# A change to a kernel

A Trainium2 kernel in Tile. Each change is traced through the code before it is run; then its result is given, and at the end why.

## The inputs

From the reference program:

~~~python
D_MODEL = 1024
BATCH = 1
SEQ = 512
DEPTH = 2
GRID_W = 64
CTX_LEN = 256
N_MIXERS = 4
Q_BLOCK = 128
ROPE_THETA = 10000.0
NORM_EPS = 1e-6
CONV_WIDTH = 31
CONV_PAD = CONV_WIDTH // 2
GQA_HEADS = 16
GQA_KV_HEADS = 4
GQA_GROUP = GQA_HEADS // GQA_KV_HEADS
GQA_HEAD_DIM = D_MODEL // GQA_HEADS
POOL_WINDOWS = (2, 4, 8, 16)
POOL_GROUP = D_MODEL // len(POOL_WINDOWS)
MLA_HEADS = 16
MLA_NOPE = 64
MLA_ROPE = 32
MLA_V = 64
MLA_QK = MLA_NOPE + MLA_ROPE
MLA_Q_LORA = 768
MLA_KV_LORA = 256
D_FF = 4 * D_MODEL
N_CONV = (DEPTH + 3) // N_MIXERS
N_GQA = (DEPTH + 2) // N_MIXERS
N_POOL = (DEPTH + 1) // N_MIXERS
N_MLA = DEPTH // N_MIXERS
DEPTH_2 = 1
EPS = 1e-6
CHUNK = 128
GM_GROUPS = 8
GM_GROUP_DIM = 64
GM_WIDTH = GM_GROUPS * GM_GROUP_DIM
WINDOW = 128
Q_HEADS = 8
KV_HEADS = 2
Q_PER_KV = Q_HEADS // KV_HEADS
HEAD_DIM = 64
ATTN_WIDTH = Q_HEADS * HEAD_DIM
KV_WIDTH = KV_HEADS * HEAD_DIM
REL_BUCKETS = 32
REL_MAX_EXACT = REL_BUCKETS // 2
REL_MAX_DIST = 128
TOP_K = 2
def setup_inputs(seed=0):
    out = dict(first_inputs(seed))
    for name, value in second_inputs(seed + 1).items():
        if name != "x":
            out[name + "_2"] = value
    return out
def setup_inputs(seed=0):
    import zlib
    import numpy as np
    out = dict(_drawn_inputs(seed))
    spreads = {}
    factors = {'ctx': 2.958,
     'norm1_g': 3.973,
     'conv_b_dw': 4.95,
     'conv_ln_g': 2.813,
     'conv_ln_b': 4.475,
     'gqa_q_norm': 8.0,
     'gqa_k_norm': 8.0,
     'attn_norm_g_2': 3.785,
     'gm_v_norm_g_2': 6.774,
     'gm_b_spatial_2': 4.823,
     'attn_sinks_2': 45.508,
     'ffn_norm_g_2': 3.121,
     'router_group_b_2': 4.605,
     'router_expert_b_2': 21.621}
    for name, (base, spread) in spreads.items():
        noise = np.random.default_rng([zlib.crc32(name.encode()), seed]).standard_normal(out[name].shape)
        drawn = base * np.exp(spread * noise) if base else spread * noise
        out[name] = __import__('jax').numpy.asarray(drawn.astype(out[name].dtype))
    for name, factor in factors.items():
        out[name] = (out[name] * factor).astype(out[name].dtype)
    return out
~~~

## The kernel

This version passes the check below. Parts that the changes do not touch are left out, as marked.

~~~python
import math
from contextlib import ExitStack
import numpy as np
import concourse.bass as bass
import concourse.tile as tile
from concourse import mybir
from concourse._compat import with_exitstack
F32 = mybir.dt.float32
R = mybir.dt.float32r
I32 = mybir.dt.int32
AF = mybir.ActivationFunctionType
ALU = mybir.AluOpType
AX = mybir.AxisListType
PSUM = bass.MemoryType.PSUM
DRAM = bass.MemoryType.DRAM
P = 128
D = 1024
KD = 8
L = 512
C = 256
T = L + C
NE = 16
EPS = 1e-6
ALLS = ((0, L, 0), (L, C, 1))
LATS = ((0, L, 0),)
# ... lines 26 to 32 stand in the diff
CPW = _o
def shape_constants():
    f = np.float32
    a = np.zeros((P, CPW), f)
    def put(n, v):
        a[:, CP[n][0]:CP[n][1]] = v
    put("ident", np.eye(P))
    put("flip", np.eye(P)[::-1])
    put("tri", np.triu(np.ones((P, P)), 1))
    put("ones", 1.0)
    b = np.zeros((P, 2))
    b[:64, 0] = 1
    b[64:, 1] = 1
    put("bones", b)
    s = np.zeros((P, 2))
    s[0::32, 0] = 1
    s[1::32, 1] = 1
    put("sel", s)
    put("eid", np.arange(16.0)[None])
# ... lines 52 to 58 stand in the diff
    rope = np.zeros((P, 2 * L + P), f)
    for p in range(P):
        d = p % 64
        ang = (row if d < 32 else col) * inv[d % 16]
        first = d % 32 < 16
        rope[p, :L] = np.cos(ang)
        rope[p, L:2 * L] = np.sin(ang) * (-1 if first else 1)
        rope[p + 16 if first else p - 16, 2 * L + p] = 1.0
    dist = np.arange(128)
    nf = np.maximum(dist, 1).astype(f)
    large = 16 + (np.log(nf / f(16)) / f(math.log(8.0)) * f(16)).astype(np.int32)
    bucket = np.where(dist < 16, dist, np.minimum(large, 31))
    rel = np.zeros((32, 768), f)
    for u in range(384):
        dd = 255 - u
        if 0 <= dd < 128:
            rel[bucket[dd], u] = 1.0
# ... lines 76 to 79 left out
def tile_kernel(ctx, tc, W, cst_d, rope_d, rel_d, out, dbg=None, stop=None):
    nc = tc.nc
    V, A, PE, G, SP = nc.vector, nc.scalar, nc.tensor, nc.gpsimd, nc.sync
    def scope():
        return ctx.enter_context(ExitStack())
    def pool(es, name, **kw):
        return es.enter_context(tc.tile_pool(name=name, bufs=1, **kw))
    const = pool(ctx, "const")
    dram = pool(ctx, "dram", space=DRAM)
    wpool = pool(ctx, "wpool")
    tmp = pool(ctx, "tmp")
    ps_state = {}
    def psum_cfg(nbig, nsmall):
        if ps_state:
            ps_state["es"].close()
        es = scope()
        ps_state.update(es=es, pool=pool(es, f"psum{nbig}{nsmall}", space=PSUM), big=nbig, small=nsmall)
    def big(name):
        return ps_state["pool"].tile([P, 1024], F32, name=name, tag="big", bufs=ps_state["big"])
    def small(name):
        return ps_state["pool"].tile([P, 512], F32, name=name, tag="small", bufs=ps_state["small"])
    def dump(name, ap):
        if dbg is not None and name in dbg:
            SP.dma_start(dbg[name], ap)
    psum_cfg(2, 4)
    cst = const.tile([P, CPW], F32, name="cst")
    A.dma_start(cst, cst_d)
    def cc(n):
        return cst[:, CP[n][0]:CP[n][1]]
    ident, ones = cc("ident"), cc("ones")
    stream = []
# ... lines 111 to 128 stand in the diff
        o = 0
        for a in srcs:
            SP.dma_start(t[:, o:o + a.shape[1], :], a)
            o += a.shape[1]
        raws[i] = t
        st["raw"] += 1
    def emit_split():
        i = st["split"]
        while st["raw"] <= i:
            emit_raw()
        _, sp, ring = stream[i]
        r = raws.pop(i)
        if sp:
            k, n = r.shape[1], r.shape[2]
            b = ring is not None and ring % 3 == 2
            pl, tg, nb = (extra["ring"], "2", 1) if b else (wpool, "", 2)
            h = pl.tile([P, k, n], R, name=f"wh{i}", tag="wh" + tg, bufs=nb)
            l = pl.tile([P, k, n], R, name=f"wl{i}", tag="wl" + tg, bufs=nb)
            A.copy(h, r)
            V.tensor_sub(l, r, h)
            splits[i] = (h, l)
        else:
            splits[i] = r
        st["split"] += 1
    def pump():
        i = st["use"]
        while st["split"] <= min(i + st["ahead"], len(stream) - 1):
            if stream[st["split"]][2] is not None and "ring" not in extra:
# ... lines 157 to 163 stand in the diff
        pump()
        i = st["use"]
        st["use"] += 1
        return splits.pop(i)
    wmod = W["w_mod"]
    def push_mod(l, b):
        for h in range(2):
            push(kview(wmod[l, h * 512:(h + 1) * 512, b * 512:(b + 1) * 512]), split=False)
    for b in (2, 3, 0, 1):
# ... lines 173 to 175 left out
    pw1 = W["conv_w_pw1"][0]
    mi = 0
    def push_pw1(j):
        for o in (D, 0):
# ... lines 180 to 189 left out
    for jj in range(4):
        push(kview(W["conv_w_pw2"][0][:, jj * 256:jj * 256 + 256]))
    def push_mlp(l):
        for fb in range(8):
            for j in range(2):
                c0 = fb * 512 + j * 256
                push(kview(W["w_ff1"][l][:, c0:c0 + 256]))
            for j in range(2):
                push(kview(W["w_ff2"][l][fb * 512:(fb + 1) * 512, j * 512:j * 512 + 512]))
    push_mlp(0)
    wqkv = W["gqa_w_qkv"][0]
    for c0 in (1024, 1280, 0, 256, 512, 768):
        push(kview(wqkv[:, c0:c0 + 256]))
    for jj in range(4):
        push(kview(W["gqa_w_o"][0][:, jj * 256:jj * 256 + 256]))
    push_mlp(1)
    win = W["w_in_2"][0]
    for c0 in (1536, 1024, 1280, 512, 768, 0, 256):
        push(kview(win[:, c0:c0 + 256]))
    wpa, wpb = W["w_proj_a_2"][0], W["w_proj_b_2"][0]
# ... lines 210 to 213 left out
    for j in range(4):
        push(kview(W["w_out_2"][0][:, j * 256:j * 256 + 256]))
    q = 0
    for e in range(NE + 1):
        if e < NE:
            for nm in ("expert_w_gate_2", "expert_w_up_2"):
                for kk in range(2):
                    push(kview(W[nm][0, e][kk * 512:(kk + 1) * 512, :]), ring=q)
                    q += 1
        if e:
            for h in range(2):
                push(kview(W["expert_w_down_2"][0, e - 1][:, h * 512:(h + 1) * 512]), ring=q)
                q += 1
    def rsqrt(v, n, pl, nm):
        y = pl.tile([P, n], F32, name=nm + "_y", tag=nm + "_y", bufs=1)
        q = pl.tile([P, n], F32, name=nm + "_q", tag=nm + "_q", bufs=1)
        V.tensor_scalar(y.bitcast(I32), v.bitcast(I32), -0.5, 1597463007.0, ALU.mult, ALU.add)
        for _ in range(3):
            V.tensor_mul(q, y, y)
            V.scalar_tensor_tensor(q, q, -0.5, v, ALU.mult, ALU.mult)
            V.scalar_tensor_tensor(y, q, 1.5, y, ALU.add, ALU.mult)
        return y
    def chunk_stats(ps, src, k, nt):
        for t in range(nt):
            c = k * nt + t
            PE.matmul(ps[:, c:c + 1], src[:, t * P:(t + 1) * P], ones[:, 0:1], start=True, stop=True)
    def stats_mean(ps, nt, nm, eps):
        m = tmp.tile([P, nt], F32, name=nm, tag="stm", bufs=2)
        V.tensor_reduce(m, ps[:, :KD * nt].rearrange("p (k t) -> p t k", k=KD), axis=AX.X, op=ALU.add)
        v = tmp.tile([P, nt], F32, name=nm + "v", tag="stv", bufs=2)
        V.tensor_scalar(v, m, 1.0 / D, eps, ALU.mult, ALU.add)
        return v
    def bcast(ps, v, nt):
        for t in range(nt):
            PE.matmul(ps[:, t * P:(t + 1) * P], v[:, t:t + 1].to_broadcast([P, P]), ident, start=True, stop=True)
    PASSES = ((0, 0), (0, 1), (1, 0))
    def mm_run(groups, nk=KD, tail=0, mid=None, kouter=False):
        def one(k, ps, w, mc, pieces, w0):
            for i, (a, b) in enumerate(PASSES):
# ... lines 253 to 279 left out
    rp = pool(rp_es, "resid", side="right")
    ctx_es = scope()
    cp_ = pool(ctx_es, "ctxp", side="right")
    X = [rp.tile([P, KD, L], F32, name="xT"), cp_.tile([P, KD, C], F32, name="xc")]
# ... lines 284 to 286 left out
    extra["mod"] = pool(mod_es, "modp", side="right")
    rows = sp.tile([88, P], F32, name="rows")
    PV = {}
    for i, (n, a) in enumerate((("c", W["c"][0]), ("cctx", W["c_ctx"]), ("n10", W["norm1_g"][0]), ("n11", W["norm1_g"][1]),
                                ("n20", W["norm2_g"][0]), ("n21", W["norm2_g"][1]), ("cb", W["conv_b_dw"][0]),
                                ("lg", W["conv_ln_g"][0]), ("lb", W["conv_ln_b"][0]), ("an", W["attn_norm_g_2"][0]),
                                ("fn", W["ffn_norm_g_2"][0]))):
# ... lines 294 to 296 left out
    A.dma_start(brows, W["b_mod"].rearrange("l (j p) -> (l j) p", p=P))
    xin = sp.tile([P, 6, D], F32, name="xin")
    for t in range(4):
        A.dma_start(xin[:, t, :], W["x"][0, t * P:(t + 1) * P, :])
    for t in range(2):
        A.dma_start(xin[:, 4 + t, :], W["ctx"][0, t * P:(t + 1) * P, :])
    wdw = sp.tile([31, D], F32, name="wdw")
    A.dma_start(wdw, W["conv_w_dw"][0])
# ... lines 305 to 308 left out
    ps = small("pps")
    PE.transpose(ps[:, 0:88], rows, ident[:88, :88])
    V.tensor_copy(pv, ps[:, 0:88])
    cs = const.tile([P, KD, 32], F32, name="cs")
    G.memset(cs, 0.0)
    A.activation(cs[:, :, 0:2], pv[:, 0:16].rearrange("p (s k) -> p k s", s=2), AF.Silu)
    ps = small("pps1")
    PE.transpose(ps[:, 0:96], brows, ident[:96, :96])
# ... lines 317 to 321 left out
        ps = small(f"gv{l}_{b}")
# ... lines 323 to 344 left out
    def square_stats(ps, k, segs, nm):
        nt = sum(s[1] for s in segs) // P
        sq = tmp.tile([P, T], F32, name=f"sq{nm}{k}", tag="sq", bufs=2)
# ... lines 348 to 358 left out
    ps = small("pps2")
# ... lines 360 to 370 left out
    def new_u(nm, segs, where=None):
# ... lines 372 to 401 left out
    def conv_mm(j):
# ... lines 403 to 405 left out
        pg, pa = big(f"pg{j}"), big(f"pa{j}")
# ... lines 407 to 460 left out
    for k in range(KD):
        sq = tmp.tile([P, T], F32, name=f"lsq{k}", tag="sq", bufs=2)
# ... lines 463 to 470 left out
    pr = big("lnrs")
# ... lines 472 to 477 left out
            V.scalar_tensor_tensor(t, t, pvk("lg", k), pr[:, o:o + w], ALU.mult, ALU.mult)
# ... lines 479 to 481 left out
    class Prep:
        def __init__(self, nm, segs, gain, shift, where=None):
# ... lines 484 to 487 left out
            if shift is not None:
                l, j = shift
                for o, w, s in segs:
                    src = modT[:, l, :, j * 8:j * 8 + 8].rearrange("p s k -> p k s")
                    if s == 0:
                        src = src[:, :, 0:1].to_broadcast([P, KD, 2])
# ... lines 494 to 518 left out
    def modprep(l, j, g, segs, nm, where=None):
# ... lines 520 to 539 left out
    def mlp(l, cur, segs, nm, make_next):
# ... lines 541 to 544 left out
        with tc.tile_pool(name="mlp" + nm, bufs=1) as mp:
# ... lines 546 to 629 left out
    with tc.tile_pool(name="gkv", bufs=1) as qp:
# ... lines 631 to 646 left out
        for m in range(2):
# ... lines 648 to 650 left out
            sq = tmp.tile([P, T], F32, name=f"ksq{m}", tag="sq", bufs=2)
# ... lines 652 to 656 left out
        for m in range(2):
            pb = big(f"vp{m}")
            mm_run([(pb, w, m * P, uj, 0)])
            kg, sq = kn[m]
# ... lines 661 to 692 left out
    with tc.tile_pool(name="gqp", bufs=1) as qp:
# ... lines 694 to 704 left out
        for m in range(8):
# ... lines 706 to 718 left out
            sq = tmp.tile([P, L], F32, name=f"qsq{m}", tag="sq", bufs=2)
# ... lines 720 to 728 left out
    with tc.tile_pool(name="attn", bufs=1) as ap_:
        units = [(m, t, u) for m in range(8) for t in range(4) for u in range(2)]
        P_, PT, PO = {}, {}, {}
        def scores(i):
            m, t, u = units[i]
            hd, kv = 2 * m + u, m // 2
# ... lines 735 to 750 left out
        def transp(i):
            p, _ = P_.pop(i)
            pt = ap_.tile([P, 6, P], F32, name=f"pt{i}", tag="pt", bufs=4)
            for g in range(2):
                tp = small(f"tp{i}{g}")
# ... lines 756 to 809 left out
    with tc.tile_pool(name="swa", bufs=1) as bq:
# ... lines 811 to 816 left out
        ps = small("relps")
# ... lines 818 to 867 left out
        wt = {}
        def cover(i):
            if i < 8:
                if i % 4 == 0:
                    wt["v"] = weights()
                t, hf = i % 4, i // 4
# ... lines 874 to 878 left out
                A.activation(vn[:, t, hf * 256:(hf + 1) * 256], ps[:, :256], AF.Gelu_apprx_tanh, scale=nx.rc[:, t:t + 1])
            else:
                f = i - 8
                if f % 2 == 0:
                    wt["u"] = weights()
                ps = small(f"u2{f}")
                mm_run([(ps, wt["u"], (f % 2) * P, lat(nx.u), 0)])
# ... lines 886 to 889 left out
        def s_scores(i):
            kv, n = units[i]
            s0 = 0 if n else P
            hs = slice(kv * 4, kv * 4 + 4)
            pbk = bq.tile([P, 4, 256], F32, name=f"sw{i}", tag="sw", bufs=3)
            sm = bq.tile([P, 4, 4], F32, name=f"ssm{i}", tag="ssm", bufs=3)
            pb = big(f"sp{i}")
            k0 = (n - 1) * P + s0
            for u in range(4):
                for j, kk in enumerate((k2h, k2l)):
# ... lines 900 to 902 left out
            V.scalar_tensor_tensor(pbk, pb.rearrange("p (u s) -> p u s", u=4)[:, :, s0:], asc[:, n:n + 1],
                                   bias[:, hs, s0:], ALU.mult, ALU.add)
            V.tensor_reduce(sm[:, 0, :], pbk, axis=AX.X, op=ALU.max)
# ... lines 906 to 909 left out
            for u in range(4):
                A.activation(pbk[:, u, :], pbk[:, u, :], AF.Exp, bias=sm[:, 1, u:u + 1], accum_out=sm[:, 3, u:u + 1])
            SB[i] = (pbk, sm)
        def s_norm(i):
            pbk, sm = SB[i]
            V.tensor_add(sm[:, 3, :], sm[:, 3, :], sm[:, 2, :])
            V.reciprocal(sm[:, 2, :], sm[:, 3, :])
            V.tensor_tensor(pbk, pbk, sm[:, 2, :, None].to_broadcast([P, 4, pbk.shape[-1]]), op=ALU.mult)
        def s_transp(i):
            kv, n = units[i]
            pbk, _ = SB.pop(i)
            pt = bq.tile([P, 2, 4, P], F32, name=f"spt{i}", tag="spt", bufs=2)
            tp = big(f"stp{i}")
            js = (0, 1) if n else (1,)
            for j in js:
                c = j - js[0]
                for u in range(4):
                    PE.transpose(tp[:, j * 512 + u * P:j * 512 + (u + 1) * P], pbk[:, u, c * P:(c + 1) * P], ident)
            j0 = js[0]
            A.copy(pt[:, j0:].rearrange("p a b q -> p (a b q)"), tp[:, j0 * 512:])
            SPT[i] = (pt, js)
        def s_values(i):
            kv, n = units[i]
            pt, js = SPT.pop(i)
            po = small(f"spo{i}")
# ... lines 935 to 956 left out
    A.dma_start(gv, W["gm_v_norm_g_2"].to_broadcast([P, 512]))
    wsl = bq.tile([P, 8, P], F32, name="wsl")
    A.dma_start(wsl, W["gm_w_spatial_2"][0].rearrange("g t s -> t g s"))
    bsb = bq.tile([P, 4, P], F32, name="bsb")
    gb = W["gm_b_spatial_2"][0].rearrange("(f u) t -> u f t", u=2)
    for u in range(2):
        A.dma_start(bsb[u * 64:(u + 1) * 64], gb[u:u + 1].to_broadcast([64, 4, P]))
    G.affine_select(wsl, wsl, [[0, 8], [-1, P]], ALU.is_ge, 0.0, base=0, channel_multiplier=1)
    wsT = bq.tile([P, 8, P], F32, name="wsT")
    at = [atb.tile([P, 4, L], R, name=n) for n in ("ath", "atl")]
    bt = [atb.tile([P, 4, L], R, name=n) for n in ("bth", "btl")]
    gsg = {}
    def gate(j):
        for g in range(2):
            w = weights()
            pb = big(f"gt{g}{j}")
            mm_run([(pb, w, i * P, lat(nx.u, i * 512), 0) for i in range(2)])
            t = atb.tile([P, 1024], F32, name=f"sg{g}{j}", tag=f"sg{g}", bufs=1)
            V.tensor_tensor(half(t), half(pb), nx.rs[:, None, :L].to_broadcast([P, 2, L]), op=ALU.mult)
            A.activation(t, t, AF.Sigmoid)
            gsg[g] = t
    def merge(j):
        w = weights()
        for g, src in enumerate((at, bt)):
            pb = big(f"pj{g}{j}")
            mm_run([(pb, w, i * P, [(i * 512, cols(src, 0, L))], 4 * g) for i in range(2)], nk=4)
            V.tensor_mul(gsg[g], pb, gsg[g])
        V.tensor_add(gsg[0], gsg[0], gsg[1])
        dst = [a[:, 2 * j:2 * j + 2, :].rearrange("p a b -> p (a b)") for a in mt2]
        A.copy(dst[0], gsg[0])
        V.tensor_sub(dst[1], gsg[0], dst[0])
# ... lines 988 to 990 left out
    pb = big("wsp")
    for g in range(8):
        PE.transpose(pb[:, g * P:(g + 1) * P], wsl[:, g, :], ident)
    A.copy(wsT.rearrange("p g t -> p (g t)"), pb)
# ... lines 995 to 997 left out
    V.tensor_scalar(vv, bag[:, :, 1], EPS, None, ALU.add)
    vr = rsqrt(vv, 4, bq, "vr")
    for t in range(4):
        V.tensor_scalar(vn[:, t, :], vn[:, t, :], bag[:, t, 0:1], vr[:, t:t + 1], ALU.subtract, ALU.mult)
        V.tensor_mul(vn[:, t, :], vn[:, t, :], gv)
    gate(0)
    for fc in range(4):
        ps = small(f"sv{fc}")
# ... lines 1006 to 1011 left out
        V.tensor_tensor(sv.rearrange("p (c t) -> p c t", c=4), ps.rearrange("p (c t) -> p c t", c=4),
                        bsb[:, fc, None, :].to_broadcast([P, 4, P]), op=ALU.add)
        V.tensor_mul(uT[:, fc, :], uT[:, fc, :], sv)
        A.copy(at[0][:, fc, :], uT[:, fc, :])
        V.tensor_sub(at[1][:, fc, :], uT[:, fc, :], at[0][:, fc, :])
        A.copy(bt[0][:, fc, :], bT[:, fc, :])
        V.tensor_sub(bt[1][:, fc, :], bT[:, fc, :], bt[0][:, fc, :])
    dump("aT", uT)
    dump("bT", bT)
    if stop == "ab":
        return
    gm_es.close()
    blk_r.close()
    mt_es = scope()
    mtp = pool(mt_es, "mt", side="right")
    mt2 = [mtp.tile([P, KD, L], R, name=n) for n in ("mh", "ml")]
    for j in range(4):
        if j:
            gate(j)
        merge(j)
# ... lines 1032 to 1043 stand in the diff
        A.dma_start(rw[:, :, 4 + 4 * g:8 + 4 * g], W["router_expert_w_2"][0, g].rearrange("(k p) e -> p k e", p=P))
    rbias = mo.tile([P, 20], F32, name="rbias")
    A.dma_start(rbias[:, 0:4], W["router_group_b_2"].to_broadcast([P, 4]))
    A.dma_start(rbias[:, 4:20], W["router_expert_b_2"].rearrange("o g e -> o (g e)").to_broadcast([P, 16]))
# ... lines 1048 to 1075 stand in the diff
        if m % 2 == 0:
# ... lines 1077 to 1093 stand in the diff
    n_ = [0]
# ... lines 1095 to 1216 stand in the diff
        pb = big(f"xe{nm}p")
        for k in range(KD):
            PE.transpose(pb[:, k * P:(k + 1) * P], xe[:, k * P:(k + 1) * P], ident)
        xh = pl.tile([P, KD, P], R, name=f"xh{nm}", tag="xh", bufs=b)
        xl = pl.tile([P, KD, P], R, name=f"xl{nm}", tag="xl", bufs=b)
        A.copy(xh.rearrange("p a b -> p (a b)"), pb)
        V.tensor_sub(xl.rearrange("p a b -> p (a b)"), pb, xh.rearrange("p a b -> p (a b)"))
        pgu = big(f"gu{nm}")
        for g in range(2):
            for kk in range(2):
                w = take(2 * g + kk)
                for k in range(4):
                    for i, (a, b_) in enumerate(((xh, 0), (xl, 0), (xh, 1))):
                        PE.matmul(pgu[:, g * 512:(g + 1) * 512], a[:, kk * 4 + k, :], w(b_, k),
                                  start=kk == 0 and k == 0 and i == 0, stop=kk == 1 and k == 3 and i == 2)
        gt = pl.tile([P, 512], F32, name=f"gt{nm}", tag="gt", bufs=b)
        A.activation(gt, pgu[:, :512], AF.Silu)
        V.tensor_mul(gt, pgu[:, 512:], gt)
        ps = small(f"hd{nm}")
        for k in range(4):
            PE.transpose(ps[:, k * P:(k + 1) * P], gt[:, k * P:(k + 1) * P], ident)
        dh = pl.tile([P, 4, P], R, name=f"dh{nm}", tag="dh", bufs=b)
        dl = pl.tile([P, 4, P], R, name=f"dl{nm}", tag="dl", bufs=b)
        A.copy(dh.rearrange("p a b -> p (a b)"), ps)
        V.tensor_sub(dl.rearrange("p a b -> p (a b)"), ps, dh.rearrange("p a b -> p (a b)"))
        ye = pl.tile([P, D], F32, name=f"ye{nm}", tag="ye", bufs=b)
        pd = big(f"pd{nm}")
        for hf in range(2):
            w = take(4 + hf)
            for k in range(4):
                for i, (a, b_) in enumerate(((dh, 0), (dl, 0), (dh, 1))):
                    PE.matmul(pd[:, hf * 512:(hf + 1) * 512], a[:, k, :], w(b_, k),
                              start=k == 0 and i == 0, stop=k == 3 and i == 2)
# ... lines 1250 to 1262 stand in the diff
        xs2 = dram.tile([NE * NR + P, D], F32, name="xs2")
        ys2 = dram.tile([NE * NR, D], F32, name="ys2")
        zo = op_.tile([P, D], F32, name="zo", tag="ye", bufs=1)
# ... lines 1266 to 1271 stand in the diff
        V.tensor_scalar(r2, r2, float(-P), None, ALU.add)
        gi2, si2 = (op_.tile([P, 8], I32, name=n) for n in ("gi2", "si2"))
        V.tensor_mul(w2, r2, ov)
# ... lines 1275 to 1281 stand in the diff
            V.tensor_scalar(hn, hn, rr[:, t:t + 1], None, ALU.mult)
            for i in range(2):
                c = i * 4 + t
                G.indirect_dma_start(out=xs2[:, :], out_offset=bass.IndirectOffsetOnAxis(ap=si2[:, c:c + 1], axis=0),
                                     in_=hn, in_offset=None)
        with tc.For_i(0, NE * 3, 1) as i:
            e = i // 3
            def take(q):
                nm = ("expert_w_gate_2", "expert_w_up_2", "expert_w_down_2")[q // 2]
                w3 = W[nm][0, bass.ds(e, 1)]
                hf = slice((q % 2) * 512, (q % 2) * 512 + 512)
                w3 = w3[:, hf, :] if q < 4 else w3[:, :, hf]
# ... lines 1294 to 1313 stand in the diff
        x = [me.tile([P, KD, P], R, name=f"x{'hl'[i]}{e}", tag=f"x{i}", bufs=2) for i in range(2)]
        for g in range(2):
            ps = small(f"xp{e}{g}")
            for k in range(4):
                PE.transpose(ps[:, k * P:(k + 1) * P], xe[:, (4 * g + k) * P:(4 * g + k + 1) * P], ident)
            d = [a[:, 4 * g:4 * g + 4, :].rearrange("p a b -> p (a b)") for a in x]
            A.copy(d[0], ps)
            V.tensor_sub(d[1], ps, d[0])
        ex_[e] = x
    def gate_up(e, g, kk):
        if g == 0 and kk == 0:
            gu[e] = big(f"gu{e}")
        x, ps = ex_[e], gu[e]
        w = weights()
        for k in range(4):
            for i, (a, b) in enumerate(((0, 0), (1, 0), (0, 1))):
                PE.matmul(ps[:, g * 512:(g + 1) * 512], x[a][:, kk * 4 + k, :], w[b][:, k, :],
                          start=kk == 0 and k == 0 and i == 0, stop=kk == 1 and k == 3 and i == 2)
    def hidden(e):
        ps = gu.pop(e)
        ex_.pop(e)
        s = rse.pop(e)
        gt = me.tile([P, 512], F32, name=f"gt{e}", tag="gt", bufs=2)
        A.activation(gt, ps[:, :512], AF.Silu, scale=s)
        V.scalar_tensor_tensor(gt, ps[:, 512:], s, gt, ALU.mult, ALU.mult)
        gu[e] = gt
    def hidden_t(e):
        gt = gu.pop(e)
        ps = small(f"hd{e}")
        for k in range(4):
            PE.transpose(ps[:, k * P:(k + 1) * P], gt[:, k * P:(k + 1) * P], ident)
# ... lines 1345 to 1369 stand in the diff
            gate_up(e, 0, 1)
            gate_up(e, 1, 0)
            if e + 1 < NE:
                x_prep(e + 1)
# ... lines 1374 to 1395 stand in the diff
        "attn_norm_g_2", "w_in_2", "gm_v_norm_g_2", "gm_w_spatial_2", "gm_b_spatial_2", "attn_sinks_2", "rel_bias_2",
        "w_proj_a_2", "w_proj_b_2", "w_out_2", "ffn_norm_g_2", "router_group_w_2", "router_group_b_2",
        "router_expert_w_2", "router_expert_b_2", "expert_w_gate_2", "expert_w_up_2", "expert_w_down_2", "final_norm_g_2"]
def kernel(**inputs):
    import concourse.bacc as bacc
    from concourse.bass_utils import run_bass_kernel_spmd
    nc = bacc.Bacc("TRN2", target_bir_lowering=False, num_devices=1)
    arrays, aps = {}, {}
# ... lines 1404 to 1406 left out
    for name in _INS:
        aps[name] = dram_in(name, np.ascontiguousarray(inputs[name]))
    consts = [dram_in(n, a) for n, a in zip(("consts", "rope", "rel"), shape_constants())]
    out = nc.dram_tensor("out_0_dram", (1, L, D), F32, kind="ExternalOutput").ap()
# ... lines 1411 to 1414 left out
~~~

## The check

Each version is built for the chip and then run in the instruction-level simulator with its race detector on. The run must end, and the outputs must be finite and agree with the reference within bounds. A version can fail by a data race, a semaphore race, a deadlock, NaN or inf, wrong values, a read of memory that it has not written, or a refusal by the build. The simulator fills memory that was never written with NaN and refuses most reads of bytes that still belong to an earlier tile. Tile gives a tile its slot at its first write; tiles of one tag take their slots in the order in which the code first writes them, while other ready work may be reordered; a deadlock over slots is found when the kernel is built.

## Change 1, to the kernel above

~~~diff
--- before.py
+++ after.py
@@ -26,7 +26,7 @@
 NEG = -1e30
 CP = {}
 _o = 0
-for _n, _w in (("ident", 128), ("flip", 128), ("tri", 128), ("ones", 128), ("bones", 2), ("sel", 2), ("eid", 16), ("prio", 4), ("dump", 1),
+for _n, _w in (("ident", 128), ("flip", 128), ("tri", 128), ("ones", 128), ("bones", 2), ("sel", 2), ("eid", 16), ("thr", 16), ("early", 16), ("dump", 1),
                ("slot", 128), ("tok", 4)):
     CP[_n] = (_o, _o + _w)
     _o += _w
@@ -52,7 +52,8 @@
     put("dump", np.arange(P)[:, None] + 3.0 * NE * P)
     put("slot", np.arange(1.0, P + 1)[None])
     put("tok", np.arange(P)[:, None] + np.arange(0.0, L, P)[None])
-    put("prio", np.array([4.0, 3.0, 2.0, 1.0])[None])
+    put("thr", np.where(np.arange(4)[None] < np.arange(4)[:, None], -1.2e-38, 0.0).reshape(1, 16))
+    put("early", np.arange(16)[None] < 14)
     row = np.repeat(np.arange(L // 64, dtype=f), 64)
     col = np.tile(np.arange(64, dtype=f), L // 64)
     inv = (f(10000.0) ** (-np.arange(16, dtype=f) / f(16))).astype(f)
@@ -111,18 +112,23 @@
     st = {"raw": 0, "split": 0, "use": 0, "ahead": 1, "deep": 3}
     raws, splits = {}, {}
     extra = {}
-    NX = 4
+    NX, NY = 5, 3
     def kview(ap2):
         return ap2.rearrange("(k p) c -> p k c", p=P)
     def push(*srcs, split=True, ring=None):
         stream.append((srcs, split, ring))
+    def slot(i):
+        q = stream[i][2]
+        return 0 if q is None else q % (3 + NX + NY)
     def emit_raw():
         i = st["raw"]
         srcs, sp, ring = stream[i]
         k, n = sum(a.shape[1] for a in srcs), srcs[0].shape[2]
         if not sp:
             t = extra["mod"].tile([P, k, n], F32, name=f"wm{i}", tag="wm", bufs=2)
-        elif ring is not None and ring % (3 + NX) >= 3:
+        elif slot(i) >= 3 + NX:
+            t = extra["ring2"].tile([P, k, n], F32, name=f"wr{i}", tag="wr3", bufs=NY)
+        elif slot(i) >= 3:
             t = extra["ring"].tile([P, k, n], F32, name=f"wr{i}", tag="wr2", bufs=NX)
         else:
             t = wpool.tile([P, k, n], F32, name=f"wr{i}", tag="wr", bufs=3)
@@ -157,7 +163,7 @@
                 break
             emit_split()
         while st["raw"] <= min(i + st["deep"], len(stream) - 1):
-            if stream[st["raw"]][2] is not None and "ring" not in extra:
+            if stream[st["raw"]][2] is not None and "ring" not in extra or slot(st["raw"]) >= 3 + NX and "ring2" not in extra:
                 break
             emit_raw()
     def weights():
@@ -1032,12 +1038,14 @@
     atb_es.close()
     hp_es.close()
     extra["ring"] = pool(ctx, "ring")
-    st["ahead"], st["deep"] = 2, 2 + 3 + NX
+    st["ahead"], st["deep"] = 2, 2 + 3 + NX + NY
     psum_cfg(2, 4)
     mo = pool(ctx, "moe")
-    xd = dram.tile([L, D], F32, name="xd")
-    ys = dram.tile([NE * P, D], F32, name="ys")
-    h2 = mo.tile([P, 4, D], F32, name="h2")
+    xd, hd = (dram.tile([L, D], F32, name=n) for n in ("xd", "hd"))
+    ys = dram.tile([(NE - 2) * P, D], F32, name="ys")
+    trir, onesr = (mo.tile([P, P], R, name=n) for n in ("trir", "onesr"))
+    A.copy(trir, cc("tri"))
+    A.copy(onesr, ones)
     rw = mtp.tile([P, KD, 20], F32, name="rw")
     A.dma_start(rw[:, :, 0:4], W["router_group_w_2"][0].rearrange("(k p) g -> p k g", p=P))
     for g in range(4):
@@ -1048,28 +1056,34 @@
     G.tensor_tensor(rw, rw, pv[:, PV["fn"]:PV["fn"] + 8, None].to_broadcast([P, KD, 20]), op=ALU.mult)
     lps = small("lgp")
     xts = {}
+    def logits(j, ks):
+        for t in range(4):
+            c = (j * 4 + t) * 20
+            for k in ks:
+                PE.matmul(lps[:, c:c + 20], X[0][:, k, t * P:(t + 1) * P], rw[:, k, :], start=k == ks[0], stop=k == ks[-1])
     def out_chunk(m, sq):
         j, i = m // 2, m % 2
-        x = X[0][:, m, :]
+        if m >= 6:
+            logits(m - 3, (m,))
+        elif i:
+            logits(j, (m - 1, m))
+        for t in range(4):
+            c = 400 + m * 4 + t
+            PE.matmul(lps[:, c:c + 1], sq[:, t * P:(t + 1) * P], ones[:, 0:1], start=True, stop=True)
         tp = small(f"xb{m}")
         for t in range(4):
-            PE.transpose(tp[:, t * P:(t + 1) * P], x[:, t * P:(t + 1) * P], ident)
-        for t in range(4):
-            c = 320 + m * 4 + t
-            PE.matmul(lps[:, c:c + 1], sq[:, t * P:(t + 1) * P], ones[:, 0:1], start=True, stop=True)
+            PE.transpose(tp[:, t * P:(t + 1) * P], X[0][:, m, t * P:(t + 1) * P], ident)
         if i == 0:
-            xts[j] = mtp.tile([P, 4, 256], F32, name=f"xt{j}", tag="xt", bufs=1)
-        else:
-            for t in range(4):
-                c = (j * 4 + t) * 20
-                for k in (m - 1, m):
-                    PE.matmul(lps[:, c:c + 20], X[0][:, k, t * P:(t + 1) * P], rw[:, k, :], start=k < m, stop=k == m)
-        tp3 = tp.rearrange("p (t c) -> p t c", t=4)
-        A.copy(h2[:, :, m * P:(m + 1) * P], tp3)
-        V.tensor_tensor(xts[j][:, :, i * P:(i + 1) * P], tp3, fnr[j][:, None, i * P:(i + 1) * P].to_broadcast([P, 4, P]),
-                        op=ALU.mult)
-        if i:
-            A.dma_start(xd[:, j * 256:j * 256 + 256].rearrange("(t p) c -> p t c", p=P), xts.pop(j))
+            xts[j] = [mtp.tile([P, 4, 256], F32, name=f"{n}{j}", tag=n, bufs=1) for n in ("xt", "ht")]
+        def rest():
+            tp3 = tp.rearrange("p (t c) -> p t c", t=4)
+            A.copy(xts[j][1][:, :, i * P:(i + 1) * P], tp3)
+            V.tensor_tensor(xts[j][0][:, :, i * P:(i + 1) * P], tp3, fnr[j][:, None, i * P:(i + 1) * P].to_broadcast([P, 4, P]),
+                            op=ALU.mult)
+            if i:
+                for dst, src in zip((xd, hd), xts.pop(j)):
+                    A.dma_start(dst[:, j * 256:j * 256 + 256].rearrange("(t p) c -> p t c", p=P), src)
+        return rest
     late = None
     fnr = {}
     for m in range(8):
@@ -1077,17 +1091,17 @@
             j = m // 2
             fnr[j] = mtp.tile([P, 256], F32, name=f"fnr{j}", tag="fnr", bufs=2)
             A.dma_start(fnr[j], W["ffn_norm_g_2"][:, j * 256:(j + 1) * 256].to_broadcast([P, 256]))
-        if m % 2 == 0:
             w = weights()
         ps = small(f"wout{m}")
         mm_run([(ps, w, (m % 2) * P, [(0, cols(mt2, 0, L))], 0)], tail=2 if m == 0 else 0)
-        if late:
-            out_chunk(*late)
+        rest = out_chunk(*late) if late else None
         V.tensor_add(X[0][:, m, :], X[0][:, m, :], ps)
         sq = tmp.tile([P, T], F32, name=f"sqf{m}", tag="sq", bufs=2)
         A.activation(sq[:, :L], X[0][:, m, :], AF.Square)
+        if rest:
+            rest()
         late = (m, sq)
-    out_chunk(*late)
+    out_chunk(*late)()
     dump("h2", X[0])
     if stop == "h2":
         return
@@ -1095,122 +1109,125 @@
     def mt(shape, dt=F32):
         n_[0] += 1
         return mo.tile([P] + list(shape), dt, name=f"rt{n_[0]}")
-    rr = rsqrt(stats_mean(lps[:, 320:352], 4, "nmf", EPS), 4, mo, "rrf")
-    lgt = mt([4, 20])
-    V.tensor_reduce(lgt.rearrange("p t e -> p (t e)"), lps[:, :320].rearrange("p (j c) -> p c j", j=4), axis=AX.X, op=ALU.add)
-    V.tensor_tensor(lgt, lgt, rr[:, :, None].to_broadcast([P, 4, 20]), op=ALU.mult)
-    V.tensor_tensor(lgt, lgt, rbias[:, None, :].to_broadcast([P, 4, 20]), op=ALU.add)
-    prio4 = cc("prio")[:, None, :].to_broadcast([P, 4, 4])
-    def bc(a, n=4):
+    def t4(a, n):
         return a[:, :, None].to_broadcast([P, 4, n])
-    def first_max(src, mx):
-        eq = mt([4, 4])
-        V.tensor_tensor(eq, src, bc(mx), op=ALU.is_equal)
-        V.tensor_mul(eq, eq, prio4)
-        m = mt([4])
-        V.tensor_reduce(m, eq, axis=AX.X, op=ALU.max)
-        o = mt([4, 4])
-        V.tensor_tensor(o, prio4, bc(m), op=ALU.is_equal)
-        return o
-    def rmax(src):
-        m = mt([4])
-        V.tensor_reduce(m, src, axis=AX.X, op=ALU.max)
-        return m
-    gmx = rmax(lgt[:, :, 0:4])
-    og = first_max(lgt[:, :, 0:4], gmx)
-    el = lgt[:, :, 4:20].rearrange("p t (g e) -> p t g e", g=4)
-    sel = mt([4, 4, 4])
-    V.tensor_tensor(sel, el, og[:, :, :, None].to_broadcast([P, 4, 4, 4]), op=ALU.mult)
-    es = mt([4, 4])
-    V.tensor_reduce(es, sel.rearrange("p t g e -> p t e g"), axis=AX.X, op=ALU.add)
-    m1 = rmax(es)
-    o1 = first_max(es, m1)
-    e2 = mt([4, 4])
-    V.scalar_tensor_tensor(e2, o1, -3e38, es, ALU.mult, ALU.add)
-    m2 = rmax(e2)
-    o2 = first_max(e2, m2)
-    o12 = mt([4, 4])
-    V.tensor_add(o12, o1, o2)
-    def spread(o):
-        f = mt([4, 4, 4])
-        V.tensor_tensor(f, og[:, :, :, None].to_broadcast([P, 4, 4, 4]), o[:, :, None, :].to_broadcast([P, 4, 4, 4]),
-                        op=ALU.mult)
-        return f.rearrange("p t g e -> p t (g e)")
-    oa = spread(o12)
+    rr = rsqrt(stats_mean(lps[:, 400:432], 4, "nmf", EPS), 4, mo, "rrf")
+    ls = mt([4, 20])
+    V.tensor_reduce(ls.rearrange("p t e -> p (t e)"), lps[:, :400].rearrange("p (j c) -> p c j", j=5), axis=AX.X, op=ALU.add)
+    V.tensor_mul(ls, ls, t4(rr, 20))
+    lg, le = mt([4, 4]), mt([4, 16])
+    V.tensor_tensor(lg, ls[:, :, 0:4], rbias[:, None, 0:4].to_broadcast([P, 4, 4]), op=ALU.add)
+    V.tensor_tensor(le, ls[:, :, 4:20], rbias[:, None, 4:20].to_broadcast([P, 4, 16]), op=ALU.add)
+    def beaten(src, n):
+        s3 = src.rearrange("p t e -> p (t e)").rearrange("p (a e) -> p a e", e=4)
+        df = mt([n, 4, 4])
+        V.tensor_tensor(df, s3[:, :, None, :].to_broadcast([P, n, 4, 4]), s3[:, :, :, None].to_broadcast([P, n, 4, 4]),
+                        op=ALU.subtract)
+        yield
+        thr = cc("thr").rearrange("p (a b) -> p a b", a=4)[:, None].to_broadcast([P, n, 4, 4])
+        V.tensor_tensor(df, df, thr, op=ALU.is_gt)
+        yield
+        c = mt([n, 4])
+        V.tensor_reduce(c, df, axis=AX.X, op=ALU.add)
+        yield c
+    for pg, pe in zip(beaten(lg, 4), beaten(le, 16)):
+        pass
+    og = mt([4, 4])
+    V.tensor_scalar(og, pg, 0.0, None, ALU.is_equal)
+    og16 = og.rearrange("p t g -> p (t g)")[:, :, None].to_broadcast([P, 16, 4])
+    oa = mt([4, 16], R)
+    v16 = lambda a: a.rearrange("p t e -> p (t e)").rearrange("p (a e) -> p a e", e=4)
+    V.scalar_tensor_tensor(v16(oa), pe, 1.5, og16, ALU.is_lt, ALU.mult)
     oaf = oa.rearrange("p t e -> p (t e)")
     ps = small("rank")
-    PE.matmul(ps[:, :64], cc("tri"), oaf, start=True, stop=False)
+    PE.matmul(ps[:, :64], trir, oaf, start=True, stop=False)
     for d in (1, 2, 3):
-        PE.matmul(ps[:, 16 * d:64], ones, oaf[:, :64 - 16 * d], start=False, stop=d == 3)
-    rk = mt([4, 16])
-    V.tensor_copy(rk, ps[:, :64].rearrange("p (t e) -> p t e", t=4))
+        PE.matmul(ps[:, 16 * d:64], onesr, oaf[:, :64 - 16 * d], start=False, stop=d == 3)
+    rkp = ps[:, :64].rearrange("p (t e) -> p t e", t=4)
     rkm = mt([4, 16])
-    V.scalar_tensor_tensor(rkm, rk, 1.0, oa, ALU.add, ALU.mult)
-    tv = mt([4, 2])
-    V.tensor_copy(tv[:, :, 0], cc("tok"))
-    V.tensor_copy(tv[:, :, 1], rr)
+    V.scalar_tensor_tensor(rkm, rkp, 1.0, oa.bitcast(F32), ALU.add, ALU.mult)
+    tv = mt([4, 4], R)
+    A.copy(tv[:, :, 0], cc("tok"))
+    A.copy(tv[:, :, 3], cc("tok"))
+    A.copy(tv[:, :, 1], rr)
+    G.tensor_sub(tv[:, :, 2], rr, tv[:, :, 1])
     SL, idx, rse, xe_, ex_ = {}, {}, {}, {}, {}
-    def slots(e, eng):
-        SL[e] = mo.tile([P, 4, P], F32, name=f"sl{e}", tag="sl", bufs=2)
-        eng.tensor_tensor(SL[e], cc("slot")[:, None, :].to_broadcast([P, 4, P]), rkm[:, :, e:e + 1].to_broadcast([P, 4, P]),
-                          op=ALU.is_equal)
+    def slots(e):
+        SL[e] = mo.tile([P, 4, P], R, name=f"sl{e}", tag="sl", bufs=2)
+        V.tensor_tensor(SL[e], cc("slot")[:, None, :].to_broadcast([P, 4, P]), rkm[:, :, e:e + 1].to_broadcast([P, 4, P]),
+                        op=ALU.is_equal)
     def index(e):
         ps = small(f"ix{e}")
-        s = SL.pop(e)
+        s = SL[e]
         for t in range(4):
-            PE.matmul(ps[:, 0:2], s[:, t, :], tv[:, t, :], start=t == 0, stop=t == 3)
+            PE.matmul(ps[:, 0:4], s[:, t, :], tv[:, t, :], start=t == 0, stop=t == 3)
         idx[e] = mo.tile([P, 1], I32, name=f"ix{e}", tag="ix", bufs=3)
         V.tensor_copy(idx[e], ps[:, 0:1])
         rse[e] = mo.tile([P, 1], F32, name=f"rs{e}", tag="rse", bufs=4)
-        V.tensor_copy(rse[e], ps[:, 1:2])
+        V.tensor_reduce(rse[e], ps[:, 1:3], axis=AX.X, op=ALU.add)
     def x_load(e):
         xe_[e] = mo.tile([P, D], F32, name=f"xe{e}", tag="xe", bufs=2)
         G.indirect_dma_start(out=xe_[e], out_offset=None, in_=xd[:, :],
                              in_offset=bass.IndirectOffsetOnAxis(ap=idx.pop(e)[:, 0:1], axis=0))
     for e in range(2):
-        slots(e, V)
+        slots(e)
         index(e)
         x_load(e)
+    rk = mt([4, 16])
+    V.tensor_copy(rk, rkp)
     cnt = mt([1])
     ps = small("cnt")
     for t in range(4):
-        PE.matmul(ps[:, :16], ones, oa[:, t, :], start=t == 0, stop=t == 3)
+        PE.matmul(ps[:, :16], onesr, oa[:, t, :], start=t == 0, stop=t == 3)
     V.tensor_reduce(cnt, ps[:, :16], axis=AX.X, op=ALU.max)
     cnti = mt([1], I32)
     V.tensor_copy(cnti, cnt)
+    gmx = mt([4])
+    V.tensor_reduce(gmx, lg, axis=AX.X, op=ALU.max)
     ge = mt([4, 4])
-    V.tensor_tensor(ge, lgt[:, :, 0:4], bc(gmx), op=ALU.subtract)
+    V.tensor_tensor(ge, lg, t4(gmx, 4), op=ALU.subtract)
     A.activation(ge, ge, AF.Exp)
+    F, mm = [], []
+    pr = mt([4, 16])
+    for i in range(2):
+        f = mt([4, 16])
+        V.scalar_tensor_tensor(v16(f), pe, float(i), og16, ALU.is_equal, ALU.mult)
+        V.tensor_mul(pr, f, le)
+        m = mt([4])
+        V.tensor_reduce(m, pr, axis=AX.X, op=ALU.add)
+        F.append(f)
+        mm.append(m)
     dd = mt([4])
-    V.tensor_sub(dd, m2, m1)
+    V.tensor_sub(dd, mm[1], mm[0])
     A.activation(dd, dd, AF.Exp)
     gsum = mt([4])
     V.tensor_reduce(gsum, ge, axis=AX.X, op=ALU.add)
     de = mt([4])
     V.scalar_tensor_tensor(de, dd, 1.0, gsum, ALU.add, ALU.mult)
-    V.reciprocal(de, de)
-    wk = mt([4, 2])
-    V.tensor_copy(wk[:, :, 0], de)
-    V.tensor_mul(wk[:, :, 1], dd, de)
-    rnk, eid = mt([2, 4]), mt([2, 4])
-    pr = mt([4, 16])
-    for i, o in enumerate((o1, o2)):
-        f = spread(o)
-        V.tensor_mul(pr, f, rk)
-        V.tensor_reduce(rnk[:, i, :], pr, axis=AX.X, op=ALU.add)
-        V.tensor_tensor(pr, f, cc("eid")[:, None, :].to_broadcast([P, 4, 16]), op=ALU.mult)
-        V.tensor_reduce(eid[:, i, :], pr, axis=AX.X, op=ALU.add)
-    fit, row = mt([2, 4]), mt([2, 4])
-    V.tensor_scalar(fit, rnk, float(P), None, ALU.is_lt)
-    V.scalar_tensor_tensor(row, eid, float(P), rnk, ALU.mult, ALU.add)
+    wk = mt([2, 4])
+    V.reciprocal(wk[:, 0, :], de)
+    V.tensor_mul(wk[:, 1, :], dd, wk[:, 0, :])
+    okm, rowm = mt([4, 16]), mt([4, 16])
+    V.scalar_tensor_tensor(okm, rk, float(P), cc("early")[:, None, :].to_broadcast([P, 4, 16]), ALU.is_lt, ALU.mult)
+    eidb = cc("eid")[:, None, :].to_broadcast([P, 4, 16])
+    V.scalar_tensor_tensor(rowm, eidb, float(P), rk, ALU.mult, ALU.add)
+    row, wf = mt([2, 4]), mt([2, 4])
+    for i in range(2):
+        V.tensor_mul(pr, F[i], okm)
+        V.tensor_reduce(wf[:, i, :], pr, axis=AX.X, op=ALU.add)
+        V.tensor_mul(pr, pr, rowm)
+        V.tensor_reduce(row[:, i, :], pr, axis=AX.X, op=ALU.add)
+    f2 = lambda a: a.rearrange("p a b -> p (a b)")
     gi = mt([8], I32)
-    f2 = lambda a: a.rearrange("p a b -> p (a b)")
-    V.tensor_mul(row, row, fit)
     V.tensor_copy(gi, f2(row))
-    wf = mt([2, 4])
-    V.tensor_tensor(wf, wk.rearrange("p t i -> p i t"), fit, op=ALU.mult)
+    V.tensor_mul(wf, wf, wk)
+    wl = mt([4, 2])
+    V.tensor_mul(wl, F[0][:, :, NE - 2:], t4(wk[:, 0, :], 2))
+    V.tensor_mul(pr[:, :, 0:2], F[1][:, :, NE - 2:], t4(wk[:, 1, :], 2))
+    V.tensor_add(wl, wl, pr[:, :, 0:2])
     mt_es.close()
     rp_es.close()
+    extra["ring2"] = pool(ctx, "ring2", side="right")
     def expert(pl, x_src, y_dst, take, nm, b):
         xe = pl.tile([P, D], F32, name=f"xe{nm}", tag="xe", bufs=b)
         A.dma_start(xe, x_src)
@@ -1250,13 +1267,9 @@
         V.tensor_copy(ye[:, :512], pd[:, :512])
         A.copy(ye[:, 512:], pd[:, 512:])
         A.dma_start(y_dst, ye)
-    def combine(pl, src, idx, wt, nm, nb=2):
-        for t in range(4):
-            for i in range(2):
-                yg = pl.tile([P, D], F32, name=f"yg{nm}{t}{i}", tag="yg", bufs=nb)
-                G.indirect_dma_start(out=yg, out_offset=None, in_=src[:, :],
-                                     in_offset=bass.IndirectOffsetOnAxis(ap=idx[:, i * 4 + t:i * 4 + t + 1], axis=0))
-                V.scalar_tensor_tensor(h2[:, t, :], yg, wt[:, i, t:t + 1], h2[:, t, :], ALU.mult, ALU.add)
+    def take_rows(dst, src, ix, c):
+        G.indirect_dma_start(out=dst, out_offset=None, in_=src[:, :],
+                             in_offset=bass.IndirectOffsetOnAxis(ap=ix[:, c:c + 1], axis=0))
     NR = 3 * P
     rv = nc.values_load(cnti[0:1, 0:1], min_val=0, max_val=L)
     with tc.If(rv > P), tc.tile_pool(name="over", bufs=1, side="right") as op_:
@@ -1266,6 +1279,12 @@
         G.memset(zo, 0.0)
         for i in range(NE * 3):
             SP.dma_start(xs2[i * P:(i + 1) * P, :], zo)
+        rnk, eid = (op_.tile([P, 2, 4], F32, name=n) for n in ("rnk", "eid"))
+        for i in range(2):
+            V.tensor_mul(pr, F[i], rk)
+            V.tensor_reduce(rnk[:, i, :], pr, axis=AX.X, op=ALU.add)
+            V.tensor_mul(pr, F[i], eidb)
+            V.tensor_reduce(eid[:, i, :], pr, axis=AX.X, op=ALU.add)
         ov, r2, w2 = (op_.tile([P, 2, 4], F32, name=n) for n in ("ov", "r2", "w2"))
         V.tensor_scalar(ov, rnk, float(P), None, ALU.is_ge)
         V.scalar_tensor_tensor(r2, eid, float(NR), rnk, ALU.mult, ALU.add)
@@ -1275,7 +1294,7 @@
         V.tensor_copy(gi2, f2(w2))
         V.scalar_tensor_tensor(w2, r2, cc("dump"), ov, ALU.subtract, ALU.mult)
         V.tensor_scalar(si2, f2(w2), cc("dump"), None, ALU.add)
-        V.tensor_tensor(w2, wk.rearrange("p t i -> p i t"), ov, op=ALU.mult)
+        V.tensor_mul(w2, wk, ov)
         for t in range(4):
             hn = op_.tile([P, D], F32, name=f"hn{t}", tag="hn", bufs=1)
             A.dma_start(hn, xd[t * P:(t + 1) * P, :])
@@ -1294,20 +1313,25 @@
                 w3 = w3.rearrange("o (k p) c -> p (o k) c", p=P)
                 now = {}
                 def part(b, k):
-                    if k // 2 not in now:
-                        r = op_.tile([P, 2, 512], F32, name=f"or{q}{k}", tag="or", bufs=1)
-                        SP.dma_start(r, w3[:, k:k + 2, :])
-                        hl = [op_.tile([P, 2, 512], R, name=f"o{i}{q}{k}", tag=f"o{i}", bufs=1) for i in range(2)]
+                    if k not in now:
+                        r = op_.tile([P, 1, 512], F32, name=f"or{q}{k}", tag="or", bufs=1)
+                        SP.dma_start(r, w3[:, k:k + 1, :])
+                        hl = [op_.tile([P, 1, 512], R, name=f"o{i}{q}{k}", tag=f"o{i}", bufs=1) for i in range(2)]
                         A.copy(hl[0], r)
                         V.tensor_sub(hl[1], r, hl[0])
-                        now[k // 2] = hl
-                    return now[k // 2][b][:, k % 2, :]
+                        now[k] = hl
+                    return now[k][b][:, 0, :]
                 return part
             expert(op_, xs2[bass.ds(i * P, P), :], ys2[bass.ds(i * P, P), :], take, "o", 1)
-        combine(op_, ys2, gi2, w2, "o", 1)
+        for t in range(4):
+            hr = op_.tile([P, D], F32, name=f"hr{t}", tag="hn", bufs=1)
+            A.dma_start(hr, hd[t * P:(t + 1) * P, :])
+            for i in range(2):
+                yg = op_.tile([P, D], F32, name=f"yg{t}{i}", tag="xe", bufs=1)
+                take_rows(yg, ys2, gi2, i * 4 + t)
+                V.scalar_tensor_tensor(hr, yg, w2[:, i, t:t + 1], hr, ALU.mult, ALU.add)
+            A.dma_start(hd[t * P:(t + 1) * P, :], hr)
     me = pool(ctx, "mex", side="right")
-    gl = me.tile([P, D], F32, name="gl")
-    A.dma_start(gl, W["final_norm_g_2"][None, :].to_broadcast([P, D]))
     gu = {}
     def x_prep(e):
         xe = xe_.pop(e)
@@ -1345,25 +1369,54 @@
         d = [me.tile([P, 4, P], R, name=f"d{'hl'[i]}{e}", tag=f"d{i}", bufs=1) for i in range(2)]
         A.copy(d[0].rearrange("p a b -> p (a b)"), ps)
         V.tensor_sub(d[1].rearrange("p a b -> p (a b)"), ps, d[0].rearrange("p a b -> p (a b)"))
-        gu[e] = (d, big(f"pd{e}"), me.tile([P, D], F32, name=f"ye{e}", tag="ye", bufs=2))
+        gu[e] = (d, big(f"pd{e}"))
+        if e < NE - 2:
+            yt[e] = me.tile([P, D], F32, name=f"ye{e}", tag="ye", bufs=2)
+    yt, sT = {}, {}
     def down(e, hf):
-        d, pd, ye = gu[e]
+        d, pd = gu[e]
         w = weights()
         for k in range(4):
             for i, (a, b) in enumerate(((0, 0), (1, 0), (0, 1))):
                 PE.matmul(pd[:, hf * 512:(hf + 1) * 512], d[a][:, k, :], w[b][:, k, :],
                           start=k == 0 and i == 0, stop=k == 3 and i == 2)
-        A.copy(ye[:, hf * 512:(hf + 1) * 512], pd[:, hf * 512:(hf + 1) * 512])
-        if hf:
-            A.dma_start(ys[e * P:(e + 1) * P, :], ye)
-            gu.pop(e)
-    slots(2, V)
+        c = slice(hf * 512, hf * 512 + 512)
+        if e < NE - 2:
+            A.copy(yt[e][:, c], pd[:, c])
+            if hf:
+                A.dma_start(ys[e * P:(e + 1) * P, :], yt.pop(e))
+        else:
+            if e == NE - 2 and hf == 0:
+                return
+            if e not in yt:
+                yt[e] = wpool.tile([P, 2, D], R, name=f"ye{e}", tag="wh", bufs=2)
+            for c in (slice(0, 512), c) if e == NE - 2 else (c,):
+                A.copy(yt[e][:, 0, c], pd[:, c])
+                V.tensor_sub(yt[e][:, 1, c], pd[:, c], yt[e][:, 0, c])
+    def spread_rows(e):
+        ps = small(f"st{e}")
+        for t in range(4):
+            PE.transpose(ps[:, t * P:(t + 1) * P], SL[e][:, t, :].bitcast(F32), ident)
+        sT[e] = me.tile([P, 4, P], R, name=f"sT{e}", tag="sT", bufs=2)
+        A.copy(sT[e].rearrange("p a b -> p (a b)"), ps)
+    def back(e, t):
+        for hf in range(2):
+            c = slice(hf * 512, hf * 512 + 512)
+            ps = small(f"bk{e}{t}{hf}")
+            for i in range(2):
+                PE.matmul(ps, sT[e][:, t, :], yt[e][:, i, c], start=i == 0, stop=i == 1)
+            h = hrow[t][:, c]
+            V.scalar_tensor_tensor(h, ps, wl[:, t, e - NE + 2:e - NE + 3], h, ALU.mult, ALU.add)
+    hrow, yg = {}, {}
+    slots(2)
     x_prep(0)
     for e in range(NE + 1):
         if e < NE:
             gate_up(e, 0, 0)
         if e + 2 < NE:
             index(e + 2)
+            if e + 2 >= NE - 2:
+                spread_rows(e + 2)
         if e:
             hidden_t(e - 1)
         if e < NE:
@@ -1374,22 +1427,39 @@
                 if e + 2 < NE:
                     x_load(e + 2)
                 if e + 3 < NE:
-                    slots(e + 3, V)
+                    slots(e + 3)
             gate_up(e, 1, 1)
             hidden(e)
+        else:
+            for t in range(4):
+                for i in range(2):
+                    V.scalar_tensor_tensor(hrow[t], yg[t, i], wf[:, i, t:t + 1], hrow[t], ALU.mult, ALU.add)
+                back(NE - 2, t)
         if e:
             down(e - 1, 0)
             down(e - 1, 1)
-    combine(me, ys, gi, wf, "", 4)
-    s = mo.tile([P, 4], F32, name="zs")
+        if e == NE - 2:
+            for t in range(4):
+                if t % 2 == 0:
+                    hp2 = extra["ring"].tile([P, 2, D], F32, name=f"hr{t}", tag="wr2", bufs=NX)
+                hrow[t] = hp2[:, t % 2, :]
+                A.dma_start(hrow[t], hd[t * P:(t + 1) * P, :])
+            for t in range(4):
+                yp = extra["ring"].tile([P, 2, D], F32, name=f"yg{t}", tag="wr2", bufs=NX)
+                for i in range(2):
+                    yg[t, i] = yp[:, i, :]
+                    take_rows(yg[t, i], ys, gi, i * 4 + t)
+            gl = extra["ring2"].tile([P, D], F32, name="gl", tag="wr3", bufs=NY)
+            A.dma_start(gl, W["final_norm_g_2"][None, :].to_broadcast([P, D]))
     for t in range(4):
-        o = me.tile([P, D], F32, name=f"o{t}", tag="yg", bufs=4)
-        A.activation(o, h2[:, t, :], AF.Square, accum_out=s[:, t:t + 1])
-    V.tensor_scalar(s, s, 1.0 / D, EPS, ALU.mult, ALU.add)
-    rr = rsqrt(s, 4, mo, "rrz")
-    for t in range(4):
-        o = me.tile([P, D], F32, name=f"p{t}", tag="yg", bufs=4)
-        V.scalar_tensor_tensor(o, h2[:, t, :], rr[:, t:t + 1], gl, ALU.mult, ALU.mult)
+        back(NE - 1, t)
+        sq = extra["ring2"].tile([P, D], F32, name=f"sz{t}", tag="wr3", bufs=NY)
+        s = mo.tile([P, 1], F32, name=f"zs{t}")
+        A.activation(sq, hrow[t], AF.Square, accum_out=s)
+        V.tensor_scalar(s, s, 1.0 / D, EPS, ALU.mult, ALU.add)
+        rr = rsqrt(s, 1, mo, f"rrz{t}")
+        o = extra["ring2"].tile([P, D], F32, name=f"o{t}", tag="wr3", bufs=NY)
+        V.scalar_tensor_tensor(o, hrow[t], rr, gl, ALU.mult, ALU.mult)
         SP.dma_start(out[0, t * P:(t + 1) * P, :], o)
 _INS = ["x", "c", "ctx", "c_ctx", "norm1_g", "norm2_g", "w_mod", "b_mod", "w_ff1", "w_ff2", "conv_w_pw1", "conv_w_dw",
         "conv_b_dw", "conv_ln_g", "conv_ln_b", "conv_w_pw2", "gqa_w_qkv", "gqa_q_norm", "gqa_k_norm", "gqa_w_o",
~~~

### Trace

1. Inventory, in diff order.
- Constants: `prio` goes; `thr` (16) and `early` (16) arrive.
- Stream: `NX, NY = 5, 3`; `slot(i)` picks `wr` (3), `wr2` (5) or `wr3` (3, pool `ring2`); `pump` gains a guard.
- `deep` becomes 13; `h2` leaves SBUF for DRAM `hd`; `ys` shrinks to 14*128 rows; `trir`, `onesr` are added.
- `lps` holds five logit groups plus statistics at column 400; `out_chunk` returns `rest`.
- Router: pairwise counts, R-typed `oa`, `tv`, `SL`; `F`, `wf`, `wl`, `row` rebuilt.
- Overflow: local `rnk`, `eid`, one-k weight parts, accumulation through `hd`.
- Expert loop: experts 14 and 15 return through `sT` and `back`; tags `wh`, `wr2`, `wr3` are reused; the final norm runs per token tile.

2. Does `lps` overflow, or does a start flag break a sum? Calls are m=1,3,5 -> `logits(0..2,(m-1,m))`, m=6 -> `logits(3,(6,))`, m=7 -> `logits(4,(7,))`. The last logit column is (4*4+3)*20+19 = 399. Statistics take 400+7*4+3 = 431, inside 512. Each t finishes its k list before the next `start=True`. The Trainium skill (PSUM) says `first_mm` clears written bits over the bank and leaves the data, so finished sums survive. The reduce reads `lps[:, :400]` with j=5, all written.

3. Is `rest` called with a stale tile? It closes over its own `tp`, `j`, `i`. At m=1 the tiles `xt0`, `ht0` come from `rest` and `out_chunk` of m=0; the second `rest` pops both and stores them. The last call is `out_chunk(*late)()`. `w = weights()` now sits under the remaining `if m % 2 == 0`, so four weights serve eight chunks as before.

4. Comparison direction: `df[a,e,e']` is s[e'] minus s[e]. `thr` at (e,e') is -1.2e-38 for e'<e, otherwise 0. A tie gives 0 > -1.2e-38 only for the earlier entry, so first wins. The diagonal gives 0 > 0, false. Ranks 0..3 are therefore distinct. `beaten(lg,4)` makes [4,4,4] and `beaten(le,16)` makes [16,4,4]; both broadcast `thr` correctly. The third yield of each generator leaves `pg`, `pe` as counts. `og` is count 0, and `pe < 1.5` times `og16` selects the top two.

5. R operands: `trir`, `onesr`, `oa` and `SL` hold 0 or 1, and `tok` is at most 511. `rr` is split into a rounded column 1 and a residual column 2, and `rse` sums `ps[:, 1:3]`. All four columns of `tv` are written before `index`. The G subtraction touches SBUF only. `rkm` takes one PSUM input, `rkp`. The rank bank stays live across `ix0` and `ix1`, three small tiles of four, and `lps` is already read, so `cnt` finds a bank.

6. Rows: for a fitting early expert the row is at most 13*128+127 = 1791, below 1792. Every other choice gives row 0 with weight 0; row 0 is written by expert 0, so it is finite. `wl` sums both choices over columns 14 and 15. A rank of 128 or more matches no `slot` value, so its row in `SL` is zero and the overflow block supplies it.

7. Raw ring: at use u splits reach u+2 and raws u+13, so u+3..u+13 are 11 tiles against 3+5+3 slots. Around w_out, index q=8 is slot 8 and `"ring2" not in extra` stops the pump; splits need only q=0,1 by then. After `ring2` opens, the next `weights()` continues with q=8,9,10. The tag order remains code order.

8. The tail counts q to 95; expert loop e=14 uses 82..87, e=15 uses 88..93, e=16 uses 94,95. Raws through 95 are emitted by use 82. Tag `wr2` holds q%11 in 3..7: 91..95. The tail then asks for two `hr` pairs and four `yg` pairs, six tiles in five slots. Can they hang? The first five need the splits of 91..95, which need only weight slots. `yg3` needs one free slot: `yg0` is released after its two adds in e=16, which wait on nothing from `yg3`. The `hr` DMA is coded on the A queue ahead of the copies that free its slot; the slot is given at first write and ready copies may be placed earlier, so the A queue is not pinned by it. A strict rotation would hand `yg3` the slot of `hr0`, but `lps` already lives through many `small` tiles in the passing version, so free slots are taken from a pool.

9. Tag `wh`: q=90,91,93,94 go there; 92 and 95 have q%3==2 and go to `ring`. `yt[14]` is first written after the matmuls with 93 in `down(14,1)`, whose slot then frees. That is why hf=0 returns early and the later loop copies both halves of `pd`. `yt[15]` is first written after the matmuls with 94, which frees the second slot. `yt[14]` is not needed back first. Size [P,2,1024] equals [P,4,512], 8 KiB. No cycle.

10. Tag `wr3`: `gl` holds one slot; `sz` and `o` alternate over two, released by the Square and by the output DMA. `gl` waits for the split of 85, long done.

11. `SL` with two slots: `slots(14)` at e=11, `slots(15)` at e=12, `spread_rows(14)` at e=12 after `index(14)`, `spread_rows(15)` at e=13. `SL[13]` is read by `index(13)` at e=11, before 15 takes its slot. The transpose gives slot by token, so `back` forms token by column, the correct orientation. `yt` columns are fully written before `back` of that expert.

12. `ys` gathers come after `down(13,1)`, the last writer. `hd` is written by `rest`, possibly updated in the If, then loaded; Tile tracks these accesses. In the overflow block `yg` shares tag `xe` and `hr` shares `hn`, both same size and sequential. `part` now loads one k; key `k` matches.

13. Space: at w_out, `h2` gives back 16 KiB against 8 for `wr2`, 4 for `ht` and a few for router tiles. In the expert phase `ring2` adds 24 and `wr2` 8, against 16+4+16 released, plus 4 for `sT`. The full total cannot be formed from the printed lines.

14. Weighing: no fault is established. The riskiest new access is the write of `yt[14]`, `yt[15]` into `wh`, closed by the early `return` at hf=0 and by 95 living in `ring`; next is `yg3`, closed by the release of `yg0`. The forecast is a pass, with unprinted space as the remaining doubt.

Verdict before the run: it passes the check (chance of passing: 80 in 100).

### Result

The version passed the check.

## Why change 1 passed

A near version deadlocked:

~~~text
DeadlockException: Deadlock detected!
Tile ye14_18453 (needed by I-18454, InstTensorCopy from kernel.py::1391) is waiting for a slot of tag 'wh' of pool 'wpool' (bufs=2); all of that tag's slots are held by wh250_18418, wh251_18437.
Tile dh15_18479 (needed by I-18481, InstTensorCopy from kernel.py::1370) is waiting for a slot of tag 'd0' of pool 'mex' (bufs=1); all of that tag's slots are held by dh14_18381.
If the tiles on a line above must be live at the same time, raise bufs= for their tag or give some of them another tag.
  line 1478, in kernel: with tile.TileContext(nc) as tc:
~~~

From that version to this one:

~~~diff
--- before.py
+++ after.py
@@ -1387,8 +1387,11 @@
                 A.dma_start(ys[e * P:(e + 1) * P, :], yt.pop(e))
         else:
-            if hf == 0:
+            if e == NE - 2 and hf == 0:
+                return
+            if e not in yt:
                 yt[e] = wpool.tile([P, 2, D], R, name=f"ye{e}", tag="wh", bufs=2)
-            A.copy(yt[e][:, 0, c], pd[:, c])
-            V.tensor_sub(yt[e][:, 1, c], pd[:, c], yt[e][:, 0, c])
+            for c in (slice(0, 512), c) if e == NE - 2 else (c,):
+                A.copy(yt[e][:, 0, c], pd[:, c])
+                V.tensor_sub(yt[e][:, 1, c], pd[:, c], yt[e][:, 0, c])
     def spread_rows(e):
         ps = small(f"st{e}")
~~~

The tightest place is the reuse of tag `wh` (bufs=2) for the result tiles of the last two experts. Indices `q` 92 and 93 feed `down(14, 0)` and `down(14, 1)`, and 94 and 95 feed expert 15. As 92 % 3 == 2, it splits into the ring pool. By the end of the `weights()` call for 92, 93 and 94 are already split (`ahead` is 2), and they fill both `wh` slots. These are `wh250` and `wh251` in the message.

The near version wrote `ye14` at `hf == 0`, before the code of `down(14, 1)`, whose matmuls are the last readers of 93. The message shows `ye14` waiting for those two tiles, and `dh15` waiting for `dh14`, which `down(14, 1)` also reads. It does not print what held those matmuls back. Likely they were ordered behind the waiting copy.

The line `if e == NE - 2 and hf == 0: return` moves the first write of `ye14` behind the matmuls that free `wh250`. The loop over `c` then copies both halves of `pd`. `ye15` may be written at `hf == 0`, because the matmuls of `down(15, 0)`, the last readers of 94, precede it. The deciding rule, that a tile takes its slot at its first write, comes from the check's text; the message confirms it.

On a chip. No chip run of this version is shown, and a pass in the simulator leaves that open.

The trace in hindsight. The forecast was right, and step 9 decided it: it placed 93 and 94 in `wh`, 92 and 95 in the ring, and tied the early `return` to the release of 93. The near run's message matches that account.

Step 7 is incomplete where it says the next `weights()` "continues with q=8,9,10". That call uses q=0 and raws reach q=13, so it emits 8 to 13; only 8, 9 and 10 go to `ring2`.

Step 8 inferred from the long-lived `lps` that freed slots come from a pool rather than in rotation, and step 13 left the full space total open. The pass settles that the build finds space and no slot cycle, `yg3` included.

To carry over. When a result tile borrows the tag of prefetched weights, list which prefetched tiles hold the slots at its first write. Then check that the last readers of at least one of them are coded before that write, or are not ordered behind it.
